# A change to a kernel

A Trainium2 kernel in Tile. Each change is traced through the code before it is run; then its result is given, and at the end why.

## The inputs

From the reference program:

~~~python
D_MODEL = 1024
BATCH = 1
SEQ = 512
DEPTH = 1
GRID_W = 64
CTX_LEN = 256
GLA_HEADS = 4
GLA_DK = 64
GLA_DV = 128
GLA_KEY = GLA_HEADS * GLA_DK
GLA_VAL = GLA_HEADS * GLA_DV
GLA_RANK = 16
GLA_CHUNK = 64
GATE_NORMALIZER = 16.0
POOL_WINDOWS = (2, 4, 8, 16)
POOL_GROUPS = 4
POOL_CH = 128
POOL_WIDTH = POOL_GROUPS * POOL_CH
N_BRANCHES = 2
N_EXPERTS = 16
D_EXPERT = 1024
EC_CAPACITY = 2
EPS = 1e-6
CTX_COLS = (GLA_KEY, GLA_VAL, GLA_RANK, GLA_RANK)
N_CTX_COLS = GLA_KEY + GLA_VAL + 2 * GLA_RANK
ALL_COLS = (N_CTX_COLS, GLA_KEY, GLA_VAL, POOL_WIDTH, N_BRANCHES * D_MODEL)
D_IN = N_CTX_COLS + GLA_KEY + GLA_VAL + POOL_WIDTH + N_BRANCHES * D_MODEL
DEPTH_2 = 2
HEAD_DIM = 64
ROPE_THETA = 10000.0
NORM_EPS = 1e-6
QUERY_BLOCK = 128
N_MEM = 256
SWA_HEADS = 8
SWA_KV_HEADS = 2
SWA_WINDOW = 128
NSA_HEADS = 8
NSA_KV_GROUPS = 2
NSA_CMP_BLOCK = 32
NSA_CMP_STRIDE = 16
NSA_SEL_BLOCK = 64
NSA_N_SEL = 16
NSA_WINDOW = 512
NSA_FORCE_BONUS = 1e4
MLA_HEADS = 8
N_BRANCH = 3
def setup_inputs(seed=0):
    out = dict(first_inputs(seed))
    for name, value in second_inputs(seed + 1).items():
        if name != "x":
            out[name + "_2"] = value
    return out
def setup_inputs(seed=0):
    import zlib
    import numpy as np
    out = dict(_drawn_inputs(seed))
    spreads = {}
    factors = {'ctx': 2.72,
     'c_ctx': 3.761,
     'norm1_g': 6.382,
     'norm2_g': 7.023,
     'b_decay': 6.935,
     'gla_norm_g': 8.0,
     'swa_sinks_2': 5.187,
     'nsa_pe_k_2': 8.0,
     'nsa_pe_v_2': 2.712,
     'mla_q_norm_2': 4.65,
     'mla_kv_norm_2': 2.802,
     'norm_xattn_2': 3.425}
    for name, (base, spread) in spreads.items():
        noise = np.random.default_rng([zlib.crc32(name.encode()), seed]).standard_normal(out[name].shape)
        drawn = base * np.exp(spread * noise) if base else spread * noise
        out[name] = jnp.asarray(drawn.astype(out[name].dtype))
    for name, factor in factors.items():
        out[name] = (out[name] * factor).astype(out[name].dtype)
    return out
~~~

## The kernel

This version passes the check below. Parts that the changes do not touch are left out, as marked.

~~~python
from contextlib import ExitStack
import concourse.bass as bass
import concourse.tile as tile
from concourse import mybir
F32 = mybir.dt.float32
F32R = mybir.dt.float32r
I32 = mybir.dt.int32
U8 = mybir.dt.uint8
AF = mybir.ActivationFunctionType
ALU = mybir.AluOpType
AX = mybir.AxisListType.X
P = 128
T = 512
NT = 4
CT = 256
D = 1024
ND = 8
EPS = 1e-6
NEG = -1e30
class Kern:
    def __init__(self, tc, a, out):
        self.tc, self.nc, self.a, self.out = tc, tc.nc, a, out
    NG, NF, NP = 10, 3, 8
    def bank(self, tag, bufs):
        return self.psum.tile([P, 512], F32, tag=tag, name=tag, bufs=bufs)
    def hi_lo(self, src, hi, lo, scale=None):
        nc = self.nc
        if scale is None:
            nc.scalar.copy(hi, src)
            nc.vector.tensor_tensor(lo, src, hi.bitcast(F32), op=ALU.subtract)
        else:
            nc.scalar.activation(hi, src, AF.Copy, scale=scale)
            nc.vector.scalar_tensor_tensor(lo, src, scale, hi.bitcast(F32), op0=ALU.mult, op1=ALU.subtract)
# ... lines 34 to 39 left out
    def piece(self, src, q, t=None):
        if t is None:
            t = self.ring.tile([P, 2, D], F32, tag="pc", name="pc", bufs=self.NP)
        self.nc.sync.dma_start(t, src[q * 256:(q + 1) * 256, :].rearrange("(k p) c -> p k c", p=P))
        return t
# ... lines 45 to 54 left out
    def mm3(self, ps, w, x, ks, start=True, stop=True):
# ... lines 56 to 61 left out
    def proj_T(self, ps, w, c, M, x, n0, N, nk, start=True, stop=True, k0=0):
# ... lines 63 to 68 left out
    def proj_tok(self, ps, w, c, C, x, n0, nk, start=True, stop=True, k0=0):
# ... lines 70 to 96 left out
        ps = self.bank(self.pst, 2)
# ... lines 98 to 104 left out
        ps = self.bank(self.pst, 2)
# ... lines 106 to 111 left out
        nc, sp = self.nc, self.sp
# ... lines 113 to 143 left out
        ps = self.bank(*(("pv", 1) if name in ("cols0", "cols1") else (self.pst, 2)))
# ... lines 145 to 147 left out
    def run(self):
        tc, nc, a = self.tc, self.nc, self.a
        with tc.tile_pool(name="cst", bufs=1, reuse_waits="tile") as self.cst, tc.tile_pool(name="dr0", bufs=1, space=bass.MemoryType.DRAM) as self.dram0, ExitStack() as self.late:
# ... lines 151 to 153 left out
            self.fill, self.side, self.kvd = [], [], [self.dram0.tile([8, P, 512], F32, name=f"kv{l}") for l in range(2)]
            self.xT = cst.tile([P, ND, T], F32, name="xT")
            self.ident = self.const("k_ident")
            self.ones = cst.tile([P, P], F32, name="ones")
# ... lines 158 to 163 left out
        src = self.a[name]
# ... lines 165 to 167 left out
    def block1(self):
        tc, nc, a = self.tc, self.nc, self.a
        with tc.tile_pool(name="wp", bufs=1, reuse_waits="tile") as self.wp, tc.tile_pool(name="b1", bufs=1, reuse_waits="tile") as self.sp, tc.tile_pool(name="dr1", bufs=1, space=bass.MemoryType.DRAM) as self.dram:
            self.wps = [self.wp]
            with tc.tile_pool(name="psA", bufs=1, space=bass.MemoryType.PSUM, reuse_waits="tile") as self.psum:
# ... lines 173 to 178 left out
        with tc.tile_pool(name="ring", bufs=1, reuse_waits="tile") as self.ring, tc.tile_pool(name="moe", bufs=1, reuse_waits="tile") as self.sp:
            self.moe()
    def ada_start(self):
        nc, sp = self.nc, self.sp
# ... lines 183 to 189 left out
        self.hi_lo(cc, ch[:, 0], ch[:, 1])
        self.ch = ch.rearrange("p z i k -> p (z i) k")
        self.ada01 = self.cst.tile([P, 2, 16], F32, name="ada01")
    def ada_first(self, n):
        nc, sp = self.nc, self.sp
        w = self.a["ada_w"][0]
        ps = self.bank("s", 2)
        for q in range(4):
# ... lines 198 to 203 left out
            if q % 2:
                w2 = self.wtiles(2, 512)
                self.hi_lo(raw, *w2)
            for i in range(2):
                k = 2 * q + i
                for z, t in enumerate(w2):
# ... lines 210 to 213 left out
        nc.scalar.copy(row, ps[:4, :])
        ps = self.bank("s", 2)
# ... lines 216 to 219 left out
        c = slice(4 * n, 4 * n + 4)
# ... lines 221 to 227 left out
    def ada_part(self, n, sp):
# ... lines 229 to 242 left out
        ps = self.bank("t", 2)
        for m in range(4):
            nc.tensor.matmul(ps[:, m:m + 1], acc[:, m * P:(m + 1) * P], self.ones[:, 0:1], start=True, stop=True)
        c = slice(4 * n, 4 * n + 4)
# ... lines 247 to 253 left out
    def modulated(self, xr, N, i, hi, lo, ks):
        nc = self.nc
        a, sh = self.ada01[:, i, 8:16], self.ada01[:, i, 0:8]
        for k in ks:
            u = self.tmp("u")[:, :N]
            nc.vector.tensor_scalar(u, xr[:, k], a[:, k:k + 1], sh[:, k:k + 1], op0=ALU.mult, op1=ALU.add)
            self.hi_lo(u, hi[:, k], lo[:, k])
    def mixer1(self):
        tc, nc, a, sp = self.tc, self.nc, self.a, self.sp
        hx = tuple(sp.tile([P, ND, T], F32R, name=f"hx{i}") for i in range(2))
        og = tuple(sp.tile([P, 4, T], F32R, tag=f"og{i}", name="og", bufs=1) for i in range(2))
        W = a["w_in"][0]
# ... lines 266 to 268 left out
        with tc.tile_pool(name="gla0", bufs=1, reuse_waits="tile") as gp:
# ... lines 270 to 278 left out
            with tc.tile_pool(name="b1c", bufs=1, side="right", reuse_waits="tile") as cp:
# ... lines 280 to 293 left out
                w = self.wload(W, 0, ND, 768, 32)
                for z, o, N in both:
                    ps = self.bank("mm", 3)
# ... lines 297 to 300 left out
                for b in range(2):
                    w = self.wload(W, 0, ND, b * P, P)
                    self.ada_part(1 + b, cp)
                    for z, o, N in both:
                        ps = self.bank("mm", 3)
                        self.proj_T(ps[:, :N], w, 0, P, z, 0, N, ND)
                        for s in range(2):
                            src = ps[s * 64:s * 64 + 64, :N]
                            nc.scalar.copy(kd[2 * b + s][0:64, o:o + N], src)
                            nc.vector.tensor_copy(kd[2 * b + s][64:128, o:o + N], src)
                for c in range(2):
                    w = [self.wload(W, q * 512, 4, 256 + c * 256, 256) for q in range(2)]
                    for t in range(6):
                        z, n0 = (hx, t * P) if t < 4 else (hc, (t - 4) * P)
                        ps = self.bank("mm", 3)
                        for q in range(2):
                            self.proj_tok(ps[:, :256], w[q], 0, 256, z, n0, 4, start=q == 0, stop=q == 1, k0=4 * q)
                        (nc.scalar.copy if t % 2 else nc.vector.tensor_copy)(vt[:, t, c * 256:c * 256 + 256], ps[:, :256])
                    self.ada_part(3 + c, cp)
            with tc.tile_pool(name="gla", bufs=1, reuse_waits="tile") as gp:
                self.gla(gp, hx, kd, vt, la, og)
                for g in range(4):
                    w = self.wload(W, 0, ND, 1568 + g * P, P)
                    ps = self.bank("mm", 3)
                    self.proj_T(ps, w, 0, P, hx, 0, T, ND)
                    u = self.gate_tile()
                    nc.scalar.copy(u, ps)
# ... lines 328 to 331 left out
        self.cstb = self.late.enter_context(tc.tile_pool(name="cstb", bufs=1, side="right", reuse_waits="tile"))
        with tc.tile_pool(name="pm", bufs=1, side="right", reuse_waits="tile") as mo:
            pm = tuple(mo.tile([P, 4, T], F32R, name=f"pm{i}") for i in range(2))
            with tc.tile_pool(name="mo", bufs=1, side="right", reuse_waits="tile") as mo:
                y0 = mo.tile([P, ND, T], F32, name="ya")
                self.fill = [lambda f=f: self.after(f) for f in gates[self.NG:]] + [lambda c=c: self.merge(0, c, og, hx, y0) for c in range(ND)]
                with tc.tile_pool(name="plp", bufs=1, reuse_waits="tile") as pp:
# ... lines 339 to 341 left out
                self.pump(len(self.fill))
                xs = [sp.tile([P, 2, D], F32, tag=f"og{i}", name="xs", bufs=1) for i in range(2)]
# ... lines 344 to 348 left out
                for c in range(ND):
                    self.merge(1, c, pm, hx, y0)
        self.hhs, self.pres, self.mr = ExitStack(), ExitStack(), ExitStack()
        right = lambda stack, name: stack.enter_context(tc.tile_pool(name=name, bufs=1, side="right", reuse_waits="tile"))
# ... lines 353 to 359 stand in the diff
    def gate_tile(self):
        return self.sp.tile([P, T], F32, tag="gate", name="gate", bufs=3)
    def after(self, f):
        with self.tc.issue_after(self.mark):
            f()
    def out_gate(self, hx, j, c):
        nc = self.nc
        w = self.wload(self.a["w_in"][0], 0, ND, 2080 + j * D + c * P, P)
        ps = self.bank("mm", 3)
        self.proj_T(ps, w, 0, P, hx, 0, T, ND)
        g = self.gate_tile()
        nc.scalar.activation(g, ps, AF.Tanh, scale=0.5)
        nc.sync.dma_start(self.gd[j][c], g)
    def merge(self, j, c, src, y, y0):
# ... lines 374 to 377 left out
        ps = self.bank("mm", 3)
# ... lines 379 to 383 left out
        nc.vector.scalar_tensor_tensor(t, g, 1.0, ps, op0=ALU.add, op1=ALU.mult)
        nc.gpsimd.tensor_tensor(t, t, y0[:, c], op=ALU.add)
        self.hi_lo(t, y[0][:, c], y[1][:, c], scale=0.5)
    def mixer1_out(self, y, xs, ep, freq, mem):
        nc, a = self.nc, self.a
        E, mp = 16, self.mrp
# ... lines 390 to 392 left out
        ps = self.bank("t", 2)
# ... lines 394 to 398 left out
        nc.scalar.activation(st[:, 0], self.ones[:, 0:NT], AF.Exp)
        psr = self.bank("pv", 1)
        acc = self.sp.tile([P, 512], F32, tag="acc", name="acc", bufs=1)
        def rows(j):
# ... lines 403 to 406 left out
            nc.scalar.copy(t, pt)
            return t
        ahead = rows(0)
        for j in range(ND):
            w = self.wload(a["w_out"][0], 0, ND, j * P, P)
            ps = self.bank("mm", 3)
# ... lines 413 to 420 left out
                nc.tensor.transpose(ps[:, t * P:(t + 1) * P], self.xT[:, j, t * P:(t + 1) * P], self.ident)
            c = slice(j * P, (j + 1) * P)
            self.hi_lo(ps.rearrange("p (t c) -> p t c", c=P), *(h[:, :, c] for h in self.hh))
            if j < 4:
# ... lines 425 to 432 stand in the diff
        ps = self.bank("t", 2)
        for t in range(NT):
            nc.tensor.transpose(ps[:, t * E:(t + 1) * E], lg[:, t * P:(t + 1) * P], self.ident[:E, :E])
        s3 = ps[:, :NT * E].rearrange("p (t e) -> p t e", e=E)
# ... lines 437 to 441 left out
        nc.vector.tensor_tensor(aff, aff, st[:, 0].unsqueeze(2).to_broadcast(B), op=ALU.subtract)
# ... lines 443 to 446 left out
        ps = self.bank("t", 2)
# ... lines 448 to 452 left out
        self.hi_lo(rt, self.rr[:, 0], self.rr[:, 1])
    def decays(self, cp, la, rT, upb):
        nc = self.nc
        es = []
        for t in range(6):
            ps = self.bank("mm", 3)
            nc.tensor.matmul(ps, rT[:, t * P:(t + 1) * P], upb, start=True, stop=True)
            if t % 2 == 0:
                two = cp.tile([P, D], F32, tag="tm4", name="tm", bufs=4)
# ... lines 462 to 464 left out
            es.append(e)
            if t % 2:
                nc.scalar.activation(two, two, AF.Exp, scale=-1.0)
        for t, e in enumerate(es):
            nc.scalar.activation(e, e, AF.Ln, bias=1.0)
            nc.gpsimd.tensor_tensor(la[:, t], la[:, t], e, op=ALU.subtract)
    def gla(self, gp, hx, kd, vt, la, og):
        nc, a, sp = self.nc, self.a, self.sp
        W = a["w_in"][0]
# ... lines 474 to 481 left out
        for h in range(4):
            b, s = divmod(h, 2)
            if s == 0:
                w = self.wload(W, 0, ND, 800 + b * P, P)
                psq = self.bank("mm", 3)
                self.proj_T(psq, w, 0, P, hx, 0, T, ND)
                qs = []
                for s2 in range(2):
# ... lines 490 to 493 left out
                    qs.append(qd)
            qd = qs[s]
            hc = slice(h * P, h * P + P)
# ... lines 497 to 499 left out
            for o, n in ((0, NT), (T, 2)):
# ... lines 501 to 509 left out
                nc.scalar.copy(B, ps[:, :N])
# ... lines 511 to 513 left out
                for d, last in ((0, 63), (1, 0)):
                    r = slice(64 * d, 64 * d + 64)
                    nc.vector.tensor_copy(dec[r, c0:c0 + 2 * n], E3[r, :, last])
                if o == 0:
                    nc.vector.tensor_tensor(q1, qd, E, op=ALU.mult)
                    for d, mid in ((0, 31), (1, 32)):
                        r = slice(64 * d, 64 * d + 64)
                        nc.vector.tensor_tensor(M3[r], B3[r], B3[r, :, mid:mid + 1].to_broadcast([64, 2 * n, 64]), op=ALU.subtract)
# ... lines 522 to 529 left out
                for d, last in ((0, 63), (1, 0)):
                    r = slice(64 * d, 64 * d + 64)
                    nc.vector.tensor_tensor(M3[r], B3[r, :, last:last + 1].to_broadcast([64, 2 * n, 64]), B3[r], op=ALU.subtract)
# ... lines 533 to 536 left out
            for g, n in ((0, 4), (4, 2)):
# ... lines 538 to 540 left out
                (nc.scalar.copy if g else nc.vector.tensor_copy)(
# ... lines 542 to 544 left out
            for t0, n in ((0, 4), (4, 2)):
                for s in range(2):
                    r = slice(64 * s, 64 * s + 64)
# ... lines 548 to 550 left out
                    (nc.scalar.copy if s else nc.vector.tensor_copy)(
# ... lines 552 to 554 left out
            def step(dst, src, n, r):
                nc.vector.scalar_tensor_tensor(dst[r], src[r], dec[r, n:n + 1], kv[r, n], op0=ALU.mult, op1=ALU.add)
            seq = []
            for d in range(2):
                r = slice(64 * d, 64 * d + 64)
# ... lines 560 to 563 left out
                for n in cn[1:-1]:
                    one.append((Sc, src, n, r))
                    src = Sc
                one.append((S[:, xn[0]], src, cn[-1], r))
                for n, m in zip(xn[:-1], xn[1:]):
                    one.append((S[:, m], S[:, n], n, r))
                seq.append(one)
# ... lines 571 to 574 left out
            for d in range(2):
                ps = self.bank("s", 2)
                r = slice(64 * d, 64 * d + 64)
                for t in range(NT):
                    tt = slice(t * P, (t + 1) * P)
                    self.mark = nc.tensor.matmul(ps[:, tt], k3[r, tt], q2[r, tt], start=True, stop=True).ins
# ... lines 581 to 587 left out
            w = self.wload(W, 0, ND, 1056 + h * P, P)
            psg = self.bank("mm", 3)
# ... lines 590 to 594 left out
            for t in range(NT):
                tt = slice(t * P, (t + 1) * P)
# ... lines 597 to 608 left out
            self.hi_lo(o, og[0][:, h], og[1][:, h], scale=0.5)
    def pool_branch(self, pp, pm):
# ... lines 611 to 613 left out
        def means(g):
# ... lines 615 to 628 left out
            self.hi_lo(pt, *ut)
# ... lines 630 to 635 left out
            nc.vector.tensor_tensor(m, m, u, op=ALU.subtract)
            mh = st[g] = [pp.tile([P, T], F32R, tag=f"mh{i}", name="mh", bufs=2) for i in range(2)]
            self.hi_lo(m, *mh)
        def groups(g):
            mh = st.pop(g)
            wg = self.wload(a["pool_w"][0, g], 0, 1, 0, P)
            ps = self.bank("mm", 3)
            self.mm3(ps, tuple((lambda k, t=t: t[:, 0, :]) for t in wg), ((lambda k: mh[0]), (lambda k: mh[1])), [(0, 0)])
            self.hi_lo(ps, pm[0][:, g], pm[1][:, g], scale=self.c1["pool_scale"][:, g:g + 1])
# ... lines 645 to 650 left out
    def moe(self):
        tc, nc, a, sp = self.tc, self.nc, self.a, self.sp
        E, CAP = 16, 64
# ... lines 654 to 663 left out
                slot[:, t, 4 * g:4 * g + 4].unsqueeze(2).to_broadcast([P, 4, CAP]), op=ALU.is_equal)
        wgt = sp.tile([CAP, E], F32, name="wgt")
        affs = sp.tile([P, NT, 48], F32R, name="affs")
        nc.gpsimd.memset(affs.bitcast(F32), 0.0)
# ... lines 668 to 675 stand in the diff
                nc.vector.max(out=m8, in_=aT)
                nc.vector.match_replace(out=aT, in_to_replace=m8, in_values=aT, imm_value=-1.0)
            nc.vector.tensor_scalar(aT, aT, 0.0, None, op0=ALU.is_lt)
            ps = self.bank("t", 2)
            for t in range(NT):
                nc.tensor.transpose(ps[:, t * E:(t + 1) * E], aT[:, t * P:(t + 1) * P], self.ident[:E, :E])
            mk = mp.tile([P, NT, E], F32, name="mk")
            nc.vector.tensor_copy(mk, ps[:, :NT * E].rearrange("p (t e) -> p t e", e=E))
# ... lines 684 to 690 stand in the diff
            for t in range(1, NT):
                nc.vector.tensor_tensor(slot[:, t:NT], slot[:, t:NT], tot[:, t - 1:t].to_broadcast([P, NT - t, E]), op=ALU.add)
# ... lines 693 to 699 stand in the diff
            fill = []
            lp = ohT = None
            def pump(n=1):
                for f in fill[:n]:
                    f()
                del fill[:n]
            def gather(g):
                t4 = mp.tile([P, 4, ND, CAP], F32, tag="xg", name="xg", bufs=2)
                gc = slice(g * 256, (g + 1) * 256)
                banks = (("x", 1), ("y", 2), ("u", 2)) if g == 0 else (("x", 1),)
                r = mp.tile([P, 256], F32, tag="rg", name="rg", bufs=1)
                ps = [None]
                for j in range(4):
                    xg[4 * g + j] = t4[:, j]
                def factors():
                    p = self.bank(*banks[-1])
                    for z in range(2):
                        for t in range(NT):
                            nc.tensor.matmul(p[:, :256], self.rr[:, z, t:t + 1].to_broadcast([P, P]), oh[:, t, gc],
                                             start=z + t == 0, stop=z == 1 and t == NT - 1)
                    nc.scalar.copy(r, p[:, :256])
                def chunk(k):
                    if k % 2 == 0 or g == 0:
                        ps[0] = self.bank(*banks[k % len(banks)])
                    o = ps[0][:, (k % 2) * 256:(k % 2) * 256 + 256]
                    for i in range(2):
                        for t in range(NT):
                            nc.tensor.matmul(o, hh[i][:, t, k * P:(k + 1) * P], oh[:, t, gc],
                                             start=i + t == 0, stop=i == 1 and t == NT - 1)
                    u = mp.tile([P, 256], F32, tag="xu", name="xu", bufs=2)
                    nc.vector.scalar_tensor_tensor(u, o, self.a2[:, k:k + 1], r, op0=ALU.mult, op1=ALU.mult)
                    nc.scalar.activation(t4[:, :, k, :], u.rearrange("p (e s) -> p e s", s=CAP), AF.Identity, bias=self.sh2[:, k:k + 1])
                return [factors] + [lambda k=k: chunk(k) for k in range(ND)]
            def slots():
                def turn(p):
                    ps = self.bank("sc", 1)
                    for t in range(NT):
                        nc.tensor.transpose(ps[:, t * P:(t + 1) * P], oh[:, t, p * P:(p + 1) * P].bitcast(F32), self.ident)
                    (nc.scalar.copy if p % 2 else nc.vector.tensor_copy)(ohT[:, p], ps)
                def weights(i):
                    ps = self.bank("sc", 1)
                    for t in range(NT):
                        nc.tensor.matmul(ps[:48, :], affs[:, t, :], oh[:, t, i * 512:(i + 1) * 512], start=t == 0, stop=t == NT - 1)
                    lo = mp.tile([E, 512], F32, tag="half", name="half", bufs=2)
                    nc.scalar.copy(lo, ps[32:48, :])
                    al = mp.tile([E, 512], F32, tag="gs", name="gs", bufs=2)
                    nc.vector.tensor_tensor(al, ps[0:E, :], lo, op=ALU.add)
                    pt = self.bank("sc", 1)
                    for e in range(8):
# ... lines 749 to 755 stand in the diff
                    for k in range(2):
                        c = 2 * q + k
                        for side in range(2):
# ... lines 759 to 764 stand in the diff
            def whole(ps, tag):
                b = mp.tile([CAP, 512], F32, tag="half", name="half", bufs=2)
                nc.scalar.copy(b, ps[64:128, :])
                s = mp.tile([CAP, 512], F32, tag=tag, name=tag, bufs=2)
                nc.vector.tensor_tensor(s, ps[0:64, :], b, op=ALU.add)
# ... lines 770 to 782 stand in the diff
                    nc.vector.tensor_tensor(u, u, g, op=ALU.mult)
                    acts[e].append(u)
            def turn(e):
                psT = self.bank("x", 1)
                for h, g in enumerate(acts.pop(e)):
# ... lines 788 to 793 left out
            def half(src, x, h):
                ps = self.bank("y", 2)
                for q in range(2):
                    t = self.ring.tile([P, 2, D], F32, tag="pc", name="pc", bufs=self.NP).rearrange("p a c -> p (a c)")
                    t = t.rearrange("p (k c) -> p k c", c=512)
                    nc.sync.dma_start(t, src[q * 512:(q + 1) * 512, h * 512:(h + 1) * 512].rearrange("(k p) c -> p k c", p=P))
                    for k in range(4):
                        c = 4 * q + k
                        s = 64 * (c % 2)
# ... lines 803 to 811 stand in the diff
                r = slice(64 * s, 64 * s + 64)
                for h in range(2):
                    y = whole(yps[h] if yps else half(W, x, h), "yo")
                    c = slice(h * 512, h * 512 + 512)
                    nc.vector.tensor_scalar(y, y, wgt[:, e:e + 1], None, op0=ALU.mult)
                    nc.scalar.copy(ys[p][0][r, c], y)
                    nc.vector.tensor_tensor(ys[p][1][r, c], y, ys[p][0][r, c].bitcast(F32), op=ALU.subtract)
            def scatter(ps_):
                def chunk(k):
                    ps = self.bank(*(("x", 1), ("g", 2), ("sc", 1), ("u", 2))[k % 4]) if ps_[0] == 7 else self.bank("sc", 1)
                    n = 0
                    for p in ps_:
                        for i in range(2):
                            nc.tensor.matmul(ps, ys[p][i][:, k * P:(k + 1) * P], ohT[:, p, :], start=n == 0, stop=n == 2 * len(ps_) - 1)
# ... lines 826 to 842 stand in the diff
                    down(e - 1)
                    if e in (4, 8, 12):
                        fill += scatter([e // 2 - 2, e // 2 - 1])
                    elif e in (14, 16):
                        fill += scatter([e // 2 - 1])
                if e < E:
                    turn(e)
            pump(len(fill))
        self.pres.close()
        self.hhs.close()
    def unit(self, name, dt=F32R):
        return self.sp.tile([P, 512], dt, tag="un", name=name, bufs=self.NU)
    def tmp(self, name, dt=F32):
        return self.sp.tile([P, 512], dt, tag="tm", name=name, bufs=5)
    def block2(self):
        tc, nc, a = self.tc, self.nc, self.a
        self.NU = 42
        self.pst = "pt"
        with (
            tc.tile_pool(name="wp2", bufs=1, reuse_waits="tile") as self.wp,
            tc.tile_pool(name="cst2", bufs=1, reuse_waits="tile") as self.cst,
            tc.tile_pool(name="b2", bufs=1, reuse_waits="tile") as self.sp,
            tc.tile_pool(name="dr2", bufs=1, space=bass.MemoryType.DRAM) as self.dram,
            tc.tile_pool(name="psD", bufs=1, space=bass.MemoryType.PSUM, reuse_waits="tile") as self.psum,
        ):
            self.wps = [self.wp]
            tabs = []
            for i in range(4):
                t = self.cst.tile([P, T], F32, name=f"rope{i}")
                nc.scalar.dma_start(t, self.roped[i])
                tabs.append(t)
# ... lines 874 to 877 left out
    def pump(self, n):
        for f in self.fill[:n]:
            f()
            if self.side:
                self.side.pop(0)()
        self.fill = self.fill[n:]
    def share(self, slots):
        self.pump(-(-len(self.fill) // slots))
    def constants2(self):
# ... lines 887 to 890 left out
        self.g2 = [{n: cols[:, off[l * 6 + i]:] for i, n in enumerate(names)} for l in range(2)]
# ... lines 892 to 938 left out
    def memory_rows(self):
# ... lines 940 to 946 left out
        nc.vector.tensor_scalar(s, s, 1.0 / D, EPS, op0=ALU.mult, op1=ALU.add)
# ... lines 948 to 951 left out
    def memory(self, tms, i):
        nc = self.nc
        g, g1 = (self.g2[l]["norm_mem_2"] for l in range(2))
        if i == 0:
            self.hm = self.mrp.tile([P, ND, 256], F32, name="hm")
        ps = self.bank("t", 2)
        m = [self.tmp("m", F32R) for _ in range(2)]
        for s in range(2):
            k, c = 2 * i + s, slice(256 * s, 256 * s + 256)
            for t in range(2):
                nc.tensor.transpose(ps[:, s * 256 + t * P:s * 256 + (t + 1) * P], tms[t][:, k * P:(k + 1) * P], self.ident)
            nc.vector.tensor_scalar(self.hm[:, k], ps[:, c], g[:, k:k + 1], None, op0=ALU.mult)
            self.hi_lo(ps[:, c], *(h[:, c] for h in m), scale=g1[:, k:k + 1])
# ... lines 965 to 969 left out
    def norm_add(self, n, k, x, square=True):
        g, acc, h = n
        hi, lo = self.unit("nh"), self.unit("nl")
        self.hi_lo(x, hi, lo, scale=g[:, k:k + 1])
        h[0].append(hi)
        h[1].append(lo)
# ... lines 976 to 978 left out
        return self.sp.tile([P, T], F32, tag="rstd", name="rstd", bufs=2)
    def norm_end(self, n):
        r = self.rtile()
        self.rstd(n[1], D, T, r)
        return n[2], r
    def first_norm(self):
# ... lines 985 to 990 left out
        for k in range(ND):
            q = slice(32 * (k % 4), 32 * (k % 4) + 32)
# ... lines 993 to 998 left out
            for ps, s in zip(psr, (sq, sg)):
                nc.tensor.matmul(ps[q, :], self.ones[:, 0:32], s, start=k < 4, stop=k > 3)
        rows = [self.tmp("row") for _ in range(2)]
        nc.scalar.copy(rows[0], psr[0])
        nc.vector.tensor_copy(rows[1], psr[1])
        ps = self.bank("pt", 2)
# ... lines 1005 to 1008 left out
        nc.vector.tensor_scalar(v, ps[:, :8], 1.0 / D, None, op0=ALU.mult)
# ... lines 1010 to 1020 left out
        self.fill += self.mem_kv(1, range(4), True)
        self.pump(4)
        self.side = [lambda k=k: keep(k) for k in range(ND)]
        return n[2], r, xd
    def mmT(self, ps, w, c, M, x, ks, start=True, stop=True, w0=0):
        nc = self.nc
        n = len(ks)
        for i, k in enumerate(ks):
# ... lines 1029 to 1032 left out
    def block128(self, src, c0, x, nk=ND, tag="mm"):
        w = self.wload(src, 0, nk, c0, P)
        ps = self.bank(tag, 2)
        self.mmT(ps, w, 0, P, x, range(nk))
        return ps
    def scaled(self, ps, r, name="sc"):
        t = self.tmp(name)
        self.nc.vector.tensor_tensor(t, ps, r, op=ALU.mult)
        return t
    def rope(self, ps, i, r=None):
# ... lines 1043 to 1052 left out
        (nc.vector if r is None else nc.gpsimd).tensor_tensor(t1, ps, cos, op=ALU.mult)
# ... lines 1054 to 1085 left out
        return self.sp.tile([P, n], F32, tag=name, name=name, bufs=4)
# ... lines 1087 to 1119 left out
    def causal_values(self, p, v, O, start=True, stop=True):
# ... lines 1121 to 1127 left out
        first = start
        for i, (blocks, uses) in enumerate(groups):
            f = self.flip([blk(*b) for b in blocks])
            for n, (c0, c1, j, o) in enumerate(uses):
                for z in range(2):
                    nc.tensor.matmul(O[:, o:o + c1 - c0], v[j], f[z][:, c0:c1], start=first,
                                     stop=stop and i == 2 and n == 1 and z == 1, skip_group_check=True)
                    first = False
# ... lines 1136 to 1203 left out
    def layer(self, l, h, r, xd):
        nc, a, xT, g = self.nc, self.a, self.xT, self.g2[l]
        W = a["w_in_2"][l]
        fill = self.fill
# ... lines 1208 to 1265 left out
            t = self.sp.tile([P, 512], F32, tag="gt", name="gl", bufs=3)
# ... lines 1267 to 1299 left out
                        nc.tensor.transpose(pt[:, t * P:(t + 1) * P], m["pc"][gr][:, t * P:(t + 1) * P], self.ident)
# ... lines 1301 to 1314 left out
        self.fill += [lambda: pair(1)] + b1[0:1] + [lambda: pair(2)] + b1[1:2] + [lambda: pair(3)] + b1[2:]
# ... lines 1316 to 1327 left out
        if l == 0:
            self.fill += self.mem_kv(1, range(4, 8))
        h, r = self.cross(l, h, r)
        return self.ffn(l, h, r)
    def gate(self, W, h, r, b, c):
        t = self.sp.tile([P, 512], F32, tag="gt", name="gt", bufs=3)
        self.nc.vector.tensor_tensor(t, self.block128(W, 2744 + b * D + c * P, h), r, op=ALU.mult)
        self.nc.scalar.activation(t, t, AF.Tanh, scale=0.5)
        return t
    def branch(self, l, b, c, g, o, y=None):
        nc, xT = self.nc, self.xT
        W = self.a[("w_br_a_2", "w_br_b_2", "w_br_c_2")[b]][l]
        ps = self.block128(W, c * P, o, 4)
# ... lines 1341 to 1344 left out
        nc.vector.scalar_tensor_tensor(t, g, 1.0, ps, op0=ALU.add, op1=ALU.mult)
        nc.gpsimd.tensor_tensor(xT[:, c], xT[:, c], t, op=ALU.add)
        if b == 2:
            hi, lo = self.unit("yh"), self.unit("yl")
            self.hi_lo(xT[:, c], hi, lo, scale=0.5)
            y[0].append(hi)
            y[1].append(lo)
    def misc(self, W, h, r, kpd):
        nc = self.nc
        raw = self.wp.tile([P, 1024], F32, tag="wr", name="wr", bufs=3)[:, :512].rearrange("p (k c) -> p k c", c=64)
        for c0, c1, s0 in ((0, 32, 2712), (32, 56, 2048)):
            nc.sync.dma_start(raw[:, :, c0:c1], W[:, s0:s0 + c1 - c0].rearrange("(k p) c -> p k c", p=P))
        nc.gpsimd.memset(raw[:, :, 56:64], 0.0)
        w = self.wp.tile([P, 1024], F32R, tag="wh", name="wh", bufs=2).rearrange("p (k c) -> p k c", c=P)
        self.hi_lo(raw, w[:, :, 0:64], w[:, :, 64:128])
        ps = self.bank("mm", 2)
# ... lines 1361 to 1363 left out
        t, f = self.tmp("mt"), self.tmp("mf")
        nc.scalar.copy(t[0:64], ps[64:128])
# ... lines 1366 to 1382 left out
        self.hi_lo(t1[0:32], kp[0][0:32], kp[1][0:32])
# ... lines 1384 to 1386 left out
    def compress(self, l, W, h, r):
# ... lines 1388 to 1394 left out
        for i in range(2):
            ps = self.block128(W, 1280 + i * P, h)
            x = self.sp.tile([P, 528], F32, tag="cx", name="cx", bufs=1)
            for g in range(2):
                gr = slice(64 * g, 64 * g + 64)
# ... lines 1400 to 1417 left out
            if i == 0:
                nc.tensor.matmul(po[0:64, 0:64], w2, zz, start=True, stop=True)
                for g in range(2):
                    for s in range(2):
                        self.hi_lo(po[0:64, g * 32:g * 32 + 32], *(bd[g][q][64 * s:64 * s + 64, 32 * s:32 * s + 32] for q in range(2)), scale=0.0625)
            else:
                nc.tensor.matmul(po[0:64, 0:64], zz, w2, start=True, stop=True)
                for g in range(2):
                    for hh in range(4):
                        rr = slice(32 * hh, 32 * hh + 32)
                        self.hi_lo(po[g * 32:g * 32 + 32, 0:64], vz[g][rr, hh, 0:64], vz[g][rr, hh, 64:128], scale=0.5)
        return bd, vz
    def cmp_probs(self, ps, gate, gr):
        nc = self.nc
        B = [P, NT, 4, 32]
        e = self.unit("pc", F32)
# ... lines 1434 to 1439 left out
        nc.vector.tensor_tensor(e3, e3, m.unsqueeze(2).to_broadcast([P, 16, 32]), op=ALU.subtract)
# ... lines 1441 to 1448 left out
    def mla_pe(self, l, ql, ped):
        nc, a = self.nc, self.a
        for g in range(2):
            w = self.wtiles(3, P)
            for k0, n in ((0, 2), (2, 1)):
                r4 = self.wraw(a["mla_w_q_b_2"][l], k0 * P, n, g * 384, 384).rearrange("p k (h e) -> p k h e", e=96)
                self.hi_lo(r4[:, :, :, 64:96], *(t[:, k0:k0 + n].rearrange("p k (h e) -> p k h e", e=32) for t in w))
            ps = self.bank("mm", 2)
# ... lines 1457 to 1459 left out
            self.hi_lo(q, *pe, scale=96 ** -0.5)
            for z in range(2):
                nc.sync.dma_start(ped[g, z], pe[z].bitcast(F32))
    def mla_pair(self, l, pp, ql, kl, ped, kpd, out):
# ... lines 1464 to 1472 left out
        self.hi_lo(r4[:, :, :, 0:64], *(t.rearrange("p k (h e) -> p k h e", e=64) for t in w))
        ps = self.bank("mm", 2)
        self.mmT(ps, w, 0, P, ql, range(3))
        for s in range(2):
            self.hi_lo(ps[64 * s:64 * s + 64], tiles[s][0][0:64], tiles[s][1][0:64], scale=96 ** -0.5)
# ... lines 1478 to 1480 left out
        self.hi_lo(r4[:, :, :, 0:64], *(t.rearrange("p k (h e) -> p k h e", e=64) for t in wk))
        self.hi_lo(r4[:, :, :, 64:128], *(t.rearrange("p k (h e) -> p k h e", e=64) for t in wv))
        ps = self.bank("mm", 2)
        self.mmT(ps, wk, 0, P, kl, range(2))
        for s in range(2):
            self.hi_lo(ps[64 * s:64 * s + 64], tiles[s][2][0:64], tiles[s][3][0:64])
        ps = self.bank("mm", 2)
        for t in range(NT):
            tt = slice(t * P, (t + 1) * P)
# ... lines 1490 to 1492 left out
                nc.tensor.matmul(ps[:, tt], kl[1][k][:, tt], wv[0][:, k, :], start=False, stop=k == 1)
        p4 = ps.rearrange("p (t h d) -> p t h d", h=2, d=64)
        for s in range(2):
            v = self.unit("mv").rearrange("p (t d) -> p t d", d=P)
# ... lines 1497 to 1522 stand in the diff
        hm = ([], [])
        d = self.kvd[l]
        def start():
            for i in range(4):
                for z in range(2):
                    m = self.unit("mh")
                    nc.sync.dma_start(m.bitcast(F32), self.memd[:, z, i])
                    hm[z].extend(m[:, 256 * s:256 * s + 256] for s in range(2))
        def part(i):
            raw = self.wraw(W, 0, ND, i * P, P)
            w = self.wtiles(ND, P)
            nc.scalar.copy(w[0], raw)
            (nc.gpsimd if pool else nc.vector).tensor_tensor(w[1], raw, w[0].bitcast(F32), op=ALU.subtract)
            ps = self.bank("mm", 2)
            self.mmT(ps[:, :256], w, 0, P, hm, range(ND))
            t = self.sp.tile([P, 512], F32R, tag="gt", name="xkv", bufs=3)
            if i < 4:
                self.hi_lo(ps[:, :256], t[:, 0:256], t[:, 256:512])
            else:
                f = self.tmp("xv")
                nc.scalar.copy(f[:, :256], ps[:, :256])
# ... lines 1544 to 1546 left out
                self.hi_lo(pt[:, :256], t[:, 0:256], t[:, 256:512])
            nc.sync.dma_start(d[i], t.bitcast(F32))
        return [start] + [lambda i=i: part(i) for i in parts]
    def cross(self, l, h, r):
# ... lines 1551 to 1554 left out
        for i in range(8):
            t = self.unit("xkv")
            nc.sync.dma_start(t.bitcast(F32), self.kvd[l][i])
            kv.append(t.rearrange("p (n c) -> p n c", n=2))
        out = ([], [])
        def query(hd, tag="mm"):
            q = self.unit("xq"), self.unit("xql")
            self.hi_lo(self.scaled(self.block128(a["w_xq_2"][l], hd * P, h, tag=tag), r), *q, scale=sc)
            return q
        def probs(hd, q):
# ... lines 1565 to 1567 left out
            for u in range(2):
                s = self.bank("s", 2)
                c = slice(2 * u, 2 * u + 2)
                for i in range(2):
                    t = 2 * u + i
                    o, tt = s[:, i * 256:(i + 1) * 256], slice(t * P, (t + 1) * P)
# ... lines 1574 to 1584 left out
        def values(hd, p):
            vt = kv[4 + hd]
            O = self.bank("o", 2)
            for j in range(2):
                f = self.flip([p[t][:, j * P:(j + 1) * P] for t in range(NT)])
                c = slice(j * P, (j + 1) * P)
# ... lines 1591 to 1594 left out
            self.hi_lo(O, hi, lo)
            out[0].append(hi)
            out[1].append(lo)
# ... lines 1598 to 1608 left out
        for j in range(ND):
            ps = self.block128(a["w_xo_2"][l], j * P, out, 4, tag="s" if j % 4 > 1 else "mm")
# ... lines 1611 to 1613 left out
    def ffn(self, l, h, r):
        nc, a, xT = self.nc, self.a, self.xT
        F = 2816
        W, Wd = a["w_gate_up_2"][l], a["w_down_2"][l]
# ... lines 1618 to 1620 left out
        for f0, nf in ((0, 13), (13, 9)):
            act = ([], [])
            for f in range(f0, f0 + nf):
                pg = self.block128(W, f * P, h)
                pu = self.block128(W, F + f * P, h, tag="s")
# ... lines 1626 to 1631 left out
                self.hi_lo(t, hi, lo, scale=0.5)
                act[0].append(hi)
                act[1].append(lo)
# ... lines 1635 to 1651 left out
    def finish(self, j):
        nc, sp, x = self.nc, self.sp, self.xT
# ... lines 1654 to 1656 left out
        if j % 4 == 0:
            self.fps = [self.bank("mm" if t < 2 else "s", 2) for t in range(NT)]
        g = self.tmp("xg")
        nc.scalar.activation(g, x[:, j], AF.Copy, scale=self.cf[:, j:j + 1])
        self.sq_acc(self.facc, x[:, j], j == 0, T)
        c = slice((j % 4) * P, (j % 4 + 1) * P)
        for t in range(NT):
            nc.tensor.transpose(self.fps[t][:, c], g[:, t * P:(t + 1) * P], self.ident)
        if j == 3:
            for t in range(NT):
                (nc.scalar.copy if t % 2 else nc.vector.tensor_copy)(self.ot[t][0], self.fps[t])
        if j == ND - 1:
            y = self.inv_rms(self.facc, D, NT)
# ... lines 1670 to 1677 left out
def constants():
# ... lines 1679 to 1686 left out
    for w in (2, 4, 8, 16):
        n = [np.minimum(np.arange(s) + w // 2, s) - np.maximum(np.arange(s) - w // 2, 0) for s in (8, 64)]
        cnt.append((n[0][:, None] * n[1][None, :]).reshape(-1))
    icnt = (1.0 / np.stack(cnt)).astype(f)
    prow, pcol = np.zeros((P, 4, NT, 8), f), np.zeros((P, 4, 64), f)
    for g, w in enumerate((2, 4, 8, 16)):
# ... lines 1693 to 1702 left out
    for n, dim in enumerate((64, 32)):
        half = dim // 2
        for p in range(P):
            d = p % dim
            if d < half:
                rot[p + half, n, p] = -1
            else:
                rot[p - half, n, p] = 1
        freq[:, n] = (10000.0 ** (-np.arange(half, dtype=np.float64) / half)).astype(f)[i % half]
# ... lines 1712 to 1743 left out
~~~

## The check

Each version is built for the chip and then run in the instruction-level simulator with its race detector on. The run must end, and the outputs must be finite and agree with the reference within bounds. A version can fail by a data race, a semaphore race, a deadlock, NaN or inf, wrong values, a read of memory that it has not written, or a refusal by the build. The simulator fills memory that was never written with NaN and refuses most reads of bytes that still belong to an earlier tile. Tile gives a tile its slot at its first write; tiles of one tag take their slots in the order in which the code first writes them, while other ready work may be reordered; a deadlock over slots is found when the kernel is built.

## Change 1, to the kernel above

~~~diff
--- before.py
+++ after.py
@@ -353,7 +353,7 @@
         hp = right(self.hhs, "hh")
         self.hh = [hp.tile([P, NT, D], F32R, name=f"hh{i}") for i in range(2)]
         pre = right(self.pres, "pre")
-        self.pre = [pre.tile([P, 2, D], F32, name=f"pre{i}") for i in range(4)]
+        self.pre = lambda: [pre.tile([P, 2, D], F32, tag=f"pre{i}", name=f"pre{i}", bufs=1) for i in range(4)]
         self.mrp = right(self.mr, "mr")
         with tc.tile_pool(name="early", bufs=1, side="right", reuse_waits="tile") as ep:
             self.mixer1_out(hx, xs, ep, freq, mem)
@@ -425,8 +425,9 @@
                 self.memory(mem, j)
             elif j < 6:
                 self.rope_tables(ep, freq, j - 4)
-        for i, t in enumerate(self.pre):
-            self.piece(a["w_gate_e"][0, 0], i, t)
+        self.wm = [t.rearrange("p a c -> p (a c)").rearrange("p (k c) -> p k c", c=256) for t in self.pre()]
+        for i, t in enumerate(self.wm):
+            nc.sync.dma_start(t, a["w_xkv_2"][0][:, i * 256:i * 256 + 256].rearrange("(k p) c -> p k c", p=P))
         rt = self.inv_rms(acc, D, NT)
         lg = mp.tile([E, T], F32, name="lg")
         nc.vector.tensor_copy(lg, psr[:E, :])
@@ -668,8 +669,17 @@
         self.hi_lo(self.aff, affs[:, :, 0:E], affs[:, :, 32:48])
         with tc.tile_pool(name="moe0", bufs=1, reuse_waits="tile") as mp, tc.tile_pool(name="psB", bufs=1, space=bass.MemoryType.PSUM, reuse_waits="tile") as self.psum:
             self.sp = sp = mp
-            self.NU = 1
             sut = self.const("k_sut", pool=mp)
+            first = [[self.piece(a[n][0, 0], q) for q in range(4)] for n in ("w_gate_e", "w_up_e")]
+            for i in range(4):
+                half, store = self.mem_kv0(i)
+                half(0)
+                if i < 3:
+                    half(1)
+                    store()
+            first.append(self.pre())
+            for q, t in enumerate(first[2][:3]):
+                self.piece(a["w_down_e"][0, 0], q, t)
             aT = self.aT
             for i in range(CAP // 8):
                 m8 = mp.tile([E, 8], F32, tag="m8", name="m8", bufs=2)
@@ -684,7 +694,7 @@
             ps = self.bank("t", 2)
             mf = mk.rearrange("p t e -> p (t e)")
             nc.tensor.matmul(ps[:, 0:64], sut, mf, start=True, stop=True)
-            nc.tensor.matmul(ps[:, 64:128], self.ones, mf, start=True, stop=True)
+            sums = nc.tensor.matmul(ps[:, 64:128], self.ones, mf, start=True, stop=True)
             tot = mp.tile([P, NT, E], F32, name="tot")
             nc.vector.tensor_copy(tot, ps[:, 64:128].rearrange("p (t e) -> p t e", e=E))
             nc.vector.tensor_scalar(slot, ps[:, 0:64].rearrange("p (t e) -> p t e", e=E), 1.0, None, op0=ALU.add)
@@ -693,7 +703,10 @@
             nc.vector.tensor_tensor(slot, slot, mk, op=ALU.mult)
             for t in range(NT):
                 one_hot(0, t)
-            self.mem_kv0()
+            with tc.issue_after(sums.ins):
+                half(1)
+            store()
+            self.piece(a["w_down_e"][0, 0], 3, first[2][3])
         self.mr.close()
         with tc.tile_pool(name="moe1", bufs=1, reuse_waits="tile") as mp, tc.tile_pool(name="psC", bufs=1, space=bass.MemoryType.PSUM, reuse_waits="tile") as self.psum:
             xg = {}
@@ -749,7 +762,7 @@
                         nc.tensor.transpose(pt[:CAP, e * E:(e + 1) * E], al[:, e * CAP:(e + 1) * CAP], self.ident[:E, :E])
                     nc.vector.tensor_copy(wgt[:, 8 * i:8 * i + 8], pt[:CAP, 8 * i:8 * i + 7 * (E + 1) + 1:E + 1])
                 return [lambda i=i: weights(i) for i in range(2)] + [lambda p=p: (turn(p), turn(p + 1)) for p in range(0, E // 2, 2)]
-            def product(src, x, tag, pre=None):
+            def product(src, x, tag, pre=None, between=()):
                 pss = [self.bank(tag, 2) for _ in range(2)]
                 for q in range(4):
                     w = pre[q] if pre else self.piece(src, q)
@@ -759,6 +772,8 @@
                             h = (c + side) % 2
                             nc.tensor.matmul(pss[h][64 * side:64 * side + 64, :], x[:, c, :], w[:, k, h * 512:(h + 1) * 512],
                                              start=c < 2, stop=c > 5)
+                    for f in between[2 * q:2 * q + 2]:
+                        f()
                     if q % 2:
                         pump()
                 return pss
@@ -770,13 +785,13 @@
                 return s
             acts, aTs, ys = {}, {}, {}
             def up(e):
-                gps = product(a["w_gate_e"][0, e], xg[e], "g", None if e else self.pre)
+                gps = product(a["w_gate_e"][0, e], xg[e], "g", None if e else first[0], () if e else rest)
                 gs = [whole(ps, "gs") for ps in gps]
                 for g in gs:
                     th = mp.tile([CAP, 512], F32, tag="half", name="th", bufs=2)
                     nc.scalar.activation(th, g, AF.Tanh, scale=0.5)
                     nc.vector.scalar_tensor_tensor(g, th, 1.0, g, op0=ALU.add, op1=ALU.mult)
-                ups = product(a["w_up_e"][0, e], xg[e], "u")
+                ups = product(a["w_up_e"][0, e], xg[e], "u", None if e else first[1])
                 acts[e] = []
                 for g, ps in zip(gs, ups):
                     u = whole(ps, "us")
@@ -803,9 +818,17 @@
                         nc.tensor.matmul(ps[s:s + 64, :], x[:, c, :], t[:, k, :], start=c < 2, stop=c > 5)
                 pump()
                 return ps
+            def late():
+                nonlocal lp, ohT
+                self.pres.close()
+                lp = self.pres.enter_context(tc.tile_pool(name="late", bufs=1, side="right", reuse_waits="tile"))
+                ohT = lp.tile([P, E // 2, T], F32R, name="ohT")
+                fill.extend(slots())
             def down(e):
                 W, x = a["w_down_e"][0, e], aTs.pop(e)
-                yps = product(W, x, "y") if e < E - 1 else None
+                yps = product(W, x, "y", None if e else first[2]) if e < E - 1 else None
+                if e == 0:
+                    late()
                 p, s = divmod(e, 2)
                 if s == 0:
                     ys[p] = tuple(lp.tile([P, D], F32R, tag=f"y{i}", name=f"y{i}", bufs=2) for i in range(2))
@@ -826,17 +849,14 @@
                             n += 1
                     nc.vector.scalar_tensor_tensor(xT[:, k], ps, self.gt2[:, k:k + 1], xT[:, k], op0=ALU.mult, op1=ALU.add)
                 return [lambda k=k: chunk(k) for k in range(ND)]
-            for f in gather(0):
+            rest = gather(0)
+            for f in rest[:5]:
                 f()
+            rest = rest[5:]
             fill += [lambda g=g: [one_hot(g, t) for t in range(NT)] for g in range(1, 4)]
             for e in range(E + 1):
                 if e < E:
                     up(e)
-                    if e == 0:
-                        self.pres.close()
-                        lp = self.pres.enter_context(tc.tile_pool(name="late", bufs=1, side="right", reuse_waits="tile"))
-                        ohT = lp.tile([P, E // 2, T], F32R, name="ohT")
-                        fill += slots()
                     if e % 4 == 0 and e + 4 < E:
                         fill += gather(e // 4 + 1)
                 if e:
@@ -1497,26 +1517,27 @@
             self.hi_lo(p4[:, :, s], v[:, :, 0:64], v[:, :, 64:128])
             t = tiles[s]
             out[2 * pp + s] = (t[0], t[1]), (t[2], t[3]), [v[:, i] for i in range(NT)]
-    def mem_kv0(self):
-        nc, W = self.nc, self.a["w_xkv_2"][0]
-        for i in range(0, 8, 2):
-            w = self.ring.tile([P, 2, D], F32, tag="pc", name="pc", bufs=self.NP).rearrange("p a c -> p (a c)")
-            w = w.rearrange("p (k c) -> p k c", c=256)
-            nc.sync.dma_start(w, W[:, i * P:i * P + 256].rearrange("(k p) c -> p k c", p=P))
-            ps = self.bank("mm", 2)
+    def mem_kv0(self, i):
+        nc, w = self.nc, self.wm[i]
+        ps = self.bank("mm", 4)
+        def half(s):
+            c = slice(s * P, s * P + P)
+            for k in range(ND):
+                lhs, rhs = (w[:, k, c], self.hm[:, k]) if i < 2 else (self.hm[:, k, c], w[:, k])
+                nc.tensor.matmul(ps[:, s * 256:s * 256 + 256], lhs, rhs, start=k == 0, stop=k == ND - 1)
+        def store():
+            f = self.mrp.tile([P, 512], F32, tag="kf", name="kf", bufs=1)
+            nc.scalar.copy(f, ps)
             for s in range(2):
-                c = slice(s * P, s * P + P)
-                for k in range(ND):
-                    lhs, rhs = (w[:, k, c], self.hm[:, k]) if i < 4 else (self.hm[:, k, c], w[:, k])
-                    nc.tensor.matmul(ps[:, s * 256:s * 256 + 256], lhs, rhs, start=k == 0, stop=k == ND - 1)
-            for s in range(2):
-                t = self.sp.tile([P, 512], F32R, tag="gt", name="xkv", bufs=4)
-                src, dst = ps[:, s * 256:s * 256 + 256], [t[:, z * 256:z * 256 + 256] for z in range(2)]
-                if i >= 4:
-                    src = ps.rearrange("p (q h d) -> p q h d", q=2, d=P)[:, :, s]
+                t = self.mrp.tile([P, 512], F32R, tag="gt", name="xkv", bufs=2)
+                src, dst = f[:, s * 256:s * 256 + 256], [t[:, z * 256:z * 256 + 256] for z in range(2)]
+                if i >= 2:
+                    src = f.rearrange("p (q h d) -> p q h d", q=2, d=P)[:, :, s]
                     dst = [z.rearrange("p (q d) -> p q d", d=P) for z in dst]
-                self.hi_lo(src, *dst)
-                nc.gpsimd.dma_start(self.kvd[0][i + s], t.bitcast(F32))
+                nc.scalar.copy(dst[0], src)
+                nc.gpsimd.tensor_tensor(dst[1], src, dst[0].bitcast(F32), op=ALU.subtract)
+                nc.gpsimd.dma_start(self.kvd[0][2 * i + s], t.bitcast(F32))
+        return half, store
     def mem_kv(self, l, parts, pool=False):
         nc, a = self.nc, self.a
         W = a["w_xkv_2"][l]
~~~

### Trace

1. Hunks in order.
 - `self.pre` becomes a lambda that makes four tiles on tags `pre0`..`pre3` (bufs=1, 8 KiB per partition each).
 - `mixer1_out` loads four column blocks of `w_xkv_2[0]` into a first set, `self.wm`.
 - `moe`, first part: `first` holds eight ring pieces plus a second `pre` set. `mem_kv0(i)` now returns `half` and `store`. `self.NU = 1` goes.
 - `sums` names the second matmul into the `t` bank, and `issue_after` places the last `half(1)` behind it.
 - `product` gains `between`, and `up(0)` uses `first[0]`, `first[1]` and `rest`.
 - `late()` takes over closing `pres`, opening pool `late`, making `ohT`, and queueing `slots()`. It is called inside `down(0)`, after the product.
 - The main loop runs five of the nine gather functions first and loses its `if e == 0` block.
 - `mem_kv0` uses bank tag `mm` with 4 bufs, and tiles `kf` and `gt` in `mrp`.

2. `pre` slots. Are the `wm` bytes overwritten while still read? Each tag has one slot. The second tile of `pre0`..`pre2` is first written by `self.piece(a["w_down_e"][0, 0], q, t)`, after both halves of i=0,1,2 stand in the code. `pre3` is rewritten only by `self.piece(..., 3, first[2][3])`, which follows the last `half(1)` and `store()`. Each DMA waits for matmul readers that precede it. No cycle shows: those matmuls need `wm`, `hm` and `sums`, none of which needs the DMA.

3. Shapes of `wm`. A tile [128, 2, 1024] flattens to 2048 and splits as k=8, c=256. The source `[:, i*256:i*256+256]` rearranges to p, 8, 256. These agree, for i=0 (columns 0..255) and i=3 (768..1023) alike.

4. Ring. `first[0]` and `first[1]` take eight `pc` tiles, exactly `NP = 8`. The old `mem_kv0` also took ring tiles; the new one takes none, so nothing needs a ninth before `up(0)` reads the eight. `up(1)` asks for its pieces after that. It closes.

5. `mem_kv0` halves. For i=3, `half(0)` fills columns 0..255 of its bank, then `half(1)` fills 256..511 later. Does the second `start` destroy the first group? The Trainium skill's PSUM page says the start flag clears written bits over the bank, not data. The first group is finished by then, so its values survive. With `mm` at 4 bufs the four banks are distinct, and with `t` at 2 that makes six. `nc.gpsimd.tensor_tensor(dst[1], src, ...)` reads `src` from `f`, which is SBUF, so GpSimd is legal there. `f` is fully written by `nc.scalar.copy(f, ps)`.

6. `mrp` gains `kf` (2 KiB) and `gt` (4 KiB) per partition, while `moe0` loses four 2 KiB tiles. The totals around `early` cannot be formed from the printed lines.

7. `between`. `gather(0)` is [factors, chunk 0..7]; `rest[:5]` runs factors and chunks 0..3, leaving chunks 4..7. In `product`, q=0 reads c=0,1 then runs chunks 4,5; q=1 reads c=2,3 then runs chunks 6,7; q=2 reads 4,5; q=3 reads 6,7. At q=2 and 3 the slices `between[4:6]` and `between[6:8]` are empty. Every slice of `xg[0]` is written before its read. Banks: `g` holds 2, and the chunks use `x`, `y`, `u`, which are not held by the gate product. No stall there.

8. Names. `late` declares `nonlocal lp, ohT`, and `lp = ohT = None` stands in `moe`. `rest` is assigned before `up(0)` is called. `down(0)` uses `lp` only after `late()`, so `ys[0]` gets a real pool. `ohT` is read by scatter at e=4 and later.

9. What else did moving `slots()` move? `slots()` returns `weights(0)`, `weights(1)` and four turns. `weights(i)` is the printed writer of `wgt`: `nc.vector.tensor_copy(wgt[:, 8 * i:8 * i + 8], ...)`. The reader is in `down`: `nc.vector.tensor_scalar(y, y, wgt[:, e:e + 1], None, op0=ALU.mult)`. Does the write still come first for e=0?

10. The old queue by hand. Initially there are three `one_hot` fills. `up(0)` has two products of four q each, pumping at q=1 and q=3, so four pumps empty the three. Then six slot functions are queued, then the nine of `gather(1)`. `up(1)` pumps four times: weights 0, weights 1, two turns. So `wgt` is complete before `down(0)`.

11. The new queue by hand. `up(0)` empties the three `one_hot` fills. `gather(1)` is queued: nine functions. `up(1)` pumps four: factors and chunks 0..2. `down(0)` runs `product(W, x, "y", first[2])`, which pumps two more: chunks 3 and 4. Then `late()` appends the six slot functions behind the leftover chunks 5, 6, 7. If the left-out lines of `turn(0)` pump as well, this changes only how many chunks are left: the slot functions are not in `fill` before `late()`.

12. Does a pump stand between `late()` and the read? The lines after it are `p, s = divmod(e, 2)`, the `ys` tiles, `r = slice(...)`, then `whole(yps[h] ..., "yo")`. Since e=0 < 15, `yps` is set and `half`, which pumps, is not called. `whole` does a copy and an add, without `pump()`. Then comes the `tensor_scalar` with `wgt[:, 0:1]`. So column 0 of `wgt` is read before any instruction that writes it has been traced.

13. Is there another writer of `wgt`? After `wgt = sp.tile([CAP, E], F32, name="wgt")` the memset is for `affs`, not `wgt`. The lines from there through the moe0 block, and the whole of `down`, are printed and write nothing to it. Tile orders a read after earlier writes only; the later `weights(0)` would merely be held behind this read. The tile has not even got a slot by a first write at this point.

14. Later trips: `down(1)` follows `up(2)`, whose pumps pass chunks 5..7 and then weights 0, so later columns may be in time. The first expert alone decides it.

15. Weighing. Slots, ring, banks and chunk order close; space is unproven but small. The early read of `wgt` in `down(0)` is fixed by the traced order and occurs on every schedule. It should be met as a read of a tile never written; if such a read were let through, NaN would spread through `ys[0]` into `xT`. The forecast is failure by a read of unwritten memory.

Verdict before the run: it reads memory that it has not written, or goes out of bounds (chance of passing: 4 in 100).

### Result

The version read memory that it had not written, or went out of bounds.

~~~text
RuntimeError: Attempt to read data for sbuf tensor wgt_4116 (id: 606) accessed memory that's potentially conflicting with
  - xs_3234 (line 343, 
~~~

## Trying a fix

Steps 9 to 13 already found this fault: `wgt_4116`, the tensor read, is `wgt`, taken by `tensor_scalar` in `down(0)`. The message, cut after "line 343,", gives that line to `xs_3234`, likely the earlier holder of the bytes. Both `weights` calls must precede that read.

~~~diff
--- before.py
+++ after.py
@@ -824,5 +824,8 @@
                 lp = self.pres.enter_context(tc.tile_pool(name="late", bufs=1, side="right", reuse_waits="tile"))
                 ohT = lp.tile([P, E // 2, T], F32R, name="ohT")
-                fill.extend(slots())
+                todo = slots()
+                for f in todo[:2]:
+                    f()
+                fill.extend(todo[2:])
             def down(e):
                 W, x = a["w_down_e"][0, e], aTs.pop(e)
~~~

Both `weights` calls now write all 16 columns of `wgt` before `down(0)` scales by it; `up(0)` has already pumped the three `one_hot` entries. They use `sc`, apart from the held `y` banks, and the `gs` tiles of `up(1)` have had their last use, so two slots suffice. The turns stay ahead of the scatters, and the queue only shortens. The risk is a second fault hidden behind this one, in space or in the late pool; it weighs modestly. Chance of passing: 84 in 100.

The patched version passed the check.

The run confirms that the first two functions of `slots()`, traced in `late()`, cure the fault. It does not test them at another point, and the patched version was not run on a chip. The change is kept. What is given up is spreading the two `weights` calls between products by pumps: both now stand in one block before the first `whole` of `down(0)`. Queued right after `up(0)`, ahead of `gather(1)`, they would also precede the read. The try's sentence "Both `weights` calls must precede that read" is too strict: `down(0)` reads column 0 alone, which `weights(0)` writes, while `weights(1)` writes columns 8 to 15, first read in `down(8)`. Calling `weights(0)` alone in `late()` was not run.

## Why change 1 failed

The deciding rule comes from the code and from how Tile orders accesses: a read waits for a write only if that write is traced before it, so a writer queued in `fill` counts only once a pump has traced it. Before the change `fill += slots()` stood after `up(0)` and ahead of `gather(1)`, so the first two of the four pumps of `up(1)` traced both `weights`.

A chip would be harmed (not run): the code scales expert 0's rows by whatever those bytes hold, and the true weights come too late.

The trace in hindsight. The forecast was right. Steps 9 to 13 decided it, by counting the order of `fill` pump by pump up to the read.

Step 15 is false in "NaN would spread through `ys[0]` into `xT`": the message puts the bytes under the earlier tile `xs`, so a read let through would likely find its leftover values (its loads are left out).

Step 11 allowed for left-out lines of `turn`, which cannot change the result. Step 6 left space open; the patched version, with the same tiles, settles it for the build. Its pass also supports steps 2, 4 and 7, in the simulator only.

To carry over. When work queued for later pumps is moved to another point, count the pumps up to the first read of the bytes that each queued function writes, and queue or call earlier those whose result is needed before the new point would let them run.
